# Filler matrix products added on the tensor engine around start-up and around the RMS-norm reductions of the final, mix-post and FFN-post norms

A Trainium2 kernel in raw Bass, reviewed for correctness before it was run.

## The reference

~~~python
import jax, jax.numpy as jnp
from jax import lax
import numpy as np
import math
D_MODEL = 1024
BATCH = 1
SEQ = 512
DEPTH = 2
MLA_HEADS = 8
MLA_NOPE = 64
MLA_ROPE = 32
MLA_V = 64
Q_LORA = 384
KV_LORA = 256
MLA_WIDTH = MLA_HEADS * MLA_V
DIL_PAIRS = ((128, 1), (512, 4), (2048, 16))
DIL_GROUPS = 3
DIL_HEADS = 8
DIL_HD = 64
DIL_WIDTH = DIL_HEADS * DIL_HD
ROT_DIM = DIL_HD // 4
MIX_WIDTH = MLA_WIDTH + DIL_WIDTH
ROPE_THETA = 500000.0
Q_BLOCK = 128
EPS = 1e-6
IN_SPLITS = (Q_LORA, KV_LORA, MLA_ROPE, MLA_WIDTH, 3 * DIL_GROUPS * DIL_WIDTH, DIL_WIDTH)
IN_WIDTH = Q_LORA + KV_LORA + MLA_ROPE + MLA_WIDTH + 3 * DIL_GROUPS * DIL_WIDTH + DIL_WIDTH
def rms_norm(x, g):
    xf = x.astype(jnp.float32)
    y = xf * lax.rsqrt(jnp.mean(xf * xf, axis=-1, keepdims=True) + EPS)
    return (y * g.astype(jnp.float32)).astype(x.dtype)
def rope_tables(seq, dim):
    inv = 1.0 / (ROPE_THETA ** (jnp.arange(0, dim, 2, dtype=jnp.float32) / dim))
    ang = jnp.arange(seq, dtype=jnp.float32)[:, None] * inv[None, :]
    return jnp.cos(ang), jnp.sin(ang)
def apply_rope(x, cos, sin):
    xf = x.astype(jnp.float32)
    x1, x2 = jnp.split(xf, 2, axis=-1)
    c = cos[:, None, :]
    s = sin[:, None, :]
    return jnp.concatenate([x1 * c - x2 * s, x1 * s + x2 * c], axis=-1).astype(x.dtype)
def partial_rope(x, cos, sin):
    return jnp.concatenate([apply_rope(x[..., :ROT_DIM], cos, sin), x[..., ROT_DIM:]], axis=-1)
def mla_attention(c_q, c_kv, k_r, q_norm_g, kv_norm_g, w_uq, w_ukv, cos, sin):
    B, S, _ = c_q.shape
    q = (rms_norm(c_q, q_norm_g) @ w_uq).reshape(B, S, MLA_HEADS, MLA_NOPE + MLA_ROPE)
    q_nope = q[..., :MLA_NOPE]
    q_rope = apply_rope(q[..., MLA_NOPE:], cos, sin)
    kv = (rms_norm(c_kv, kv_norm_g) @ w_ukv).reshape(B, S, MLA_HEADS, MLA_NOPE + MLA_V)
    k_nope = kv[..., :MLA_NOPE]
    v = kv[..., MLA_NOPE:]
    k_rope = apply_rope(k_r[:, :, None, :], cos, sin)[:, :, 0, :]
    scale = (MLA_NOPE + MLA_ROPE) ** -0.5
    nb = S // Q_BLOCK
    qn_b = q_nope.reshape(B, nb, Q_BLOCK, MLA_HEADS, MLA_NOPE).swapaxes(0, 1)
    qr_b = q_rope.reshape(B, nb, Q_BLOCK, MLA_HEADS, MLA_ROPE).swapaxes(0, 1)
    def block(args):
        qn, qr = args
        s = (jnp.einsum('bqhd,bkhd->bhqk', qn, k_nope).astype(jnp.float32)
             + jnp.einsum('bqhr,bkr->bhqk', qr, k_rope).astype(jnp.float32)) * scale
        p = jax.nn.softmax(s, axis=-1)
        return jnp.einsum('bhqk,bkhd->bqhd', p.astype(v.dtype), v)
    o = lax.map(block, (qn_b, qr_b))
    return o.swapaxes(0, 1).reshape(B, S, MLA_WIDTH)
def to_strided(t, d):
    B, S = t.shape[:2]
    rest = t.shape[2:]
    return t.reshape(B, S // d, d, *rest).swapaxes(1, 2).reshape(B * d, S // d, *rest)
def from_strided(t, B, d):
    L = t.shape[1]
    rest = t.shape[2:]
    return t.reshape(B, d, L, *rest).swapaxes(1, 2).reshape(B, L * d, *rest)
def banded_attention(q, k, v, half):
    N, L, H, Dh = q.shape
    nb = -(-L // half)
    Lp = nb * half
    pad = Lp - L
    qp = jnp.pad(q, ((0, 0), (0, pad), (0, 0), (0, 0))).reshape(N, nb, half, H, Dh)
    def key_windows(t):
        tp = jnp.pad(t, ((0, 0), (half, pad + half), (0, 0), (0, 0))).reshape(N, nb + 2, half, H, Dh)
        return jnp.concatenate([tp[:, :-2], tp[:, 1:-1], tp[:, 2:]], axis=2)
    kw = key_windows(k)
    vw = key_windows(v)
    qpos = jnp.arange(Lp).reshape(nb, half)
    kpos = (jnp.arange(nb)[:, None] - 1) * half + jnp.arange(3 * half)[None, :]
    valid = ((jnp.abs(qpos[:, :, None] - kpos[:, None, :]) <= half)
             & (kpos[:, None, :] >= 0) & (kpos[:, None, :] < L))
    s = jnp.einsum('nbqhd,nbkhd->nbhqk', qp, kw).astype(jnp.float32) * (Dh ** -0.5)
    s = jnp.where(valid[None, :, None], s, -jnp.inf)
    m = jnp.max(s, axis=-1, keepdims=True)
    e = jnp.exp(s - m)
    l = jnp.sum(e, axis=-1, keepdims=True)
    o = jnp.einsum('nbhqk,nbkhd->nbqhd', (e / l).astype(v.dtype), vw)
    lse = (m + jnp.log(l))[..., 0]
    o = o.reshape(N, Lp, H, Dh)[:, :L]
    lse = lse.swapaxes(2, 3).reshape(N, Lp, H)[:, :L]
    return o, lse
def dilated_attention(dil_qkv, cos, sin):
    B, S, _ = dil_qkv.shape
    qkv = dil_qkv.reshape(B, S, DIL_GROUPS, 3, DIL_HEADS, DIL_HD)
    outs, lses = [], []
    for g, (window, dil) in enumerate(DIL_PAIRS):
        q = partial_rope(qkv[:, :, g, 0], cos, sin)
        k = partial_rope(qkv[:, :, g, 1], cos, sin)
        v = qkv[:, :, g, 2]
        o, lse = banded_attention(to_strided(q, dil), to_strided(k, dil), to_strided(v, dil),
                                  window // (2 * dil))
        outs.append(from_strided(o, B, dil))
        lses.append(from_strided(lse, B, dil))
    alpha = jax.nn.softmax(jnp.stack(lses, axis=0), axis=0)
    out = jnp.einsum('gbsh,gbshd->bshd', alpha, jnp.stack(outs, axis=0).astype(jnp.float32))
    return out.astype(dil_qkv.dtype).reshape(B, S, DIL_WIDTH)
def first_inputs(seed: int = 0) -> dict:
    key = jax.random.key(seed)
    ks = jax.random.split(key, 10)
    f32 = jnp.float32
    x = jax.random.normal(ks[0], (BATCH, SEQ, D_MODEL), f32)
    norm_g = 1.0 + 0.02 * jax.random.normal(ks[1], (DEPTH, D_MODEL), f32)
    w_in = jax.random.normal(ks[2], (DEPTH, D_MODEL, IN_WIDTH), f32) * D_MODEL ** -0.5
    q_norm_g = 1.0 + 0.02 * jax.random.normal(ks[3], (DEPTH, Q_LORA), f32)
    kv_norm_g = 1.0 + 0.02 * jax.random.normal(ks[4], (DEPTH, KV_LORA), f32)
    w_uq = jax.random.normal(ks[5], (DEPTH, Q_LORA, MLA_HEADS * (MLA_NOPE + MLA_ROPE)), f32) * Q_LORA ** -0.5
    w_ukv = jax.random.normal(ks[6], (DEPTH, KV_LORA, MLA_HEADS * (MLA_NOPE + MLA_V)), f32) * KV_LORA ** -0.5
    w_out = jax.random.normal(ks[7], (DEPTH, MIX_WIDTH, D_MODEL), f32) * MIX_WIDTH ** -0.5
    final_g = 1.0 + 0.02 * jax.random.normal(ks[8], (D_MODEL,), f32)
    return {"x": x, "norm_g": norm_g, "w_in": w_in, "q_norm_g": q_norm_g, "kv_norm_g": kv_norm_g,
            "w_uq": w_uq, "w_ukv": w_ukv, "w_out": w_out, "final_g": final_g}
def first_block(x, norm_g, w_in, q_norm_g, kv_norm_g, w_uq, w_ukv, w_out, final_g):
    S = x.shape[1]
    cos_m, sin_m = rope_tables(S, MLA_ROPE)
    cos_d, sin_d = rope_tables(S, ROT_DIM)
    split_points = [sum(IN_SPLITS[:i + 1]) for i in range(len(IN_SPLITS) - 1)]
    for layer in range(DEPTH):
        h = rms_norm(x, norm_g[layer])
        p = h @ w_in[layer]
        c_q, c_kv, k_r, gate_a, dil_qkv, gate_b = jnp.split(p, split_points, axis=-1)
        a = mla_attention(c_q, c_kv, k_r, q_norm_g[layer], kv_norm_g[layer],
                          w_uq[layer], w_ukv[layer], cos_m, sin_m) * jax.nn.silu(gate_a)
        b = dilated_attention(dil_qkv, cos_d, sin_d) * jax.nn.silu(gate_b)
        x = x + jnp.concatenate([a, b], axis=-1) @ w_out[layer]
    return rms_norm(x, final_g)
DEPTH_2 = 1
CHUNK = 64
N_HEADS = 16
N_KV_HEADS = 4
HEAD_DIM = 64
WINDOW = 128
WINDOW_CHUNKS = WINDOW // CHUNK
N_BUCKETS = 32
MAX_DISTANCE = 128
LRU_WIDTH = D_MODEL
LRU_BLOCKS = 16
LRU_BLOCK = LRU_WIDTH // LRU_BLOCKS
CONV_WIDTH = 4
LRU_C = 8.0
D_FF = 2816
RMS_EPS = 1e-6
Q_W = N_HEADS * HEAD_DIM
KV_W = N_KV_HEADS * HEAD_DIM
IN_W = Q_W + 2 * KV_W + 2 * LRU_WIDTH
N_BRANCHES = 2
NEG_INF = -1e30
def rms_norm_2(x, g):
    xf = x.astype(jnp.float32)
    y = xf * lax.rsqrt(jnp.mean(xf * xf, axis=-1, keepdims=True) + RMS_EPS)
    return (y * g.astype(jnp.float32)).astype(x.dtype)
def swiglu(x, w1, w3, w2):
    return (jax.nn.silu(x @ w1) * (x @ w3)) @ w2
def t5_bucket(rel):
    nb = N_BUCKETS // 2
    max_exact = nb // 2
    ret = jnp.where(rel > 0, nb, 0)
    n = jnp.abs(rel)
    nf = jnp.maximum(n, 1).astype(jnp.float32)
    large = max_exact + (jnp.log(nf / max_exact) / math.log(MAX_DISTANCE / max_exact)
                         * (nb - max_exact)).astype(jnp.int32)
    large = jnp.minimum(large, nb - 1)
    return ret + jnp.where(n < max_exact, n, large)
def band_rel_bias(table):
    kb = (WINDOW_CHUNKS + 1) * CHUNK
    i = jnp.arange(CHUNK)[:, None]
    j = jnp.arange(kb)[None, :]
    buckets = t5_bucket(j - WINDOW_CHUNKS * CHUNK - i)
    return jnp.transpose(table[buckets], (2, 0, 1))
def causal_conv(x, w, b):
    s = x.shape[1]
    xp = jnp.pad(x, ((0, 0), (CONV_WIDTH - 1, 0), (0, 0)))
    y = b
    for tap in range(CONV_WIDTH):
        y = y + xp[:, tap:tap + s] * w[tap]
    return y
def rg_lru(x, wa, ba, wx, bx, lam):
    b, s, _ = x.shape
    xf = x.astype(jnp.float32)
    xb = xf.reshape(b, s, LRU_BLOCKS, LRU_BLOCK)
    r = jax.nn.sigmoid(jnp.einsum('bshi,hij->bshj', xb, wa.astype(jnp.float32)).reshape(b, s, LRU_WIDTH) + ba)
    ig = jax.nn.sigmoid(jnp.einsum('bshi,hij->bshj', xb, wx.astype(jnp.float32)).reshape(b, s, LRU_WIDTH) + bx)
    log_a = -LRU_C * r * jax.nn.softplus(-lam.astype(jnp.float32))
    a = jnp.exp(log_a)
    u = jnp.sqrt(-jnp.expm1(2.0 * log_a)) * (ig * xf)
    def combine(c1, c2):
        a1, b1 = c1
        a2, b2 = c2
        return a1 * a2, a2 * b1 + b2
    _, h = lax.associative_scan(combine, (a, u), axis=1)
    return h.astype(x.dtype)
def swa_sink_attention(q, k, v, sinks, bias):
    b, s, _ = q.shape
    nc = s // CHUNK
    kb = (WINDOW_CHUNKS + 1) * CHUNK
    rep = N_HEADS // N_KV_HEADS
    qc = q.reshape(b, nc, CHUNK, N_KV_HEADS, rep, HEAD_DIM)
    pad = ((0, 0), (WINDOW_CHUNKS * CHUNK, 0), (0, 0))
    kp = jnp.pad(k, pad).reshape(b, nc + WINDOW_CHUNKS, CHUNK, N_KV_HEADS, HEAD_DIM)
    vp = jnp.pad(v, pad).reshape(b, nc + WINDOW_CHUNKS, CHUNK, N_KV_HEADS, HEAD_DIM)
    kband = jnp.concatenate([kp[:, w:w + nc] for w in range(WINDOW_CHUNKS + 1)], axis=2)
    vband = jnp.concatenate([vp[:, w:w + nc] for w in range(WINDOW_CHUNKS + 1)], axis=2)
    sc = jnp.einsum('bnqgrd,bnkgd->bngrqk', qc, kband).astype(jnp.float32) * (HEAD_DIM ** -0.5)
    sc = sc + bias.astype(jnp.float32).reshape(N_KV_HEADS, rep, CHUNK, kb)
    key_chunk = jnp.arange(nc)[:, None] - WINDOW_CHUNKS + jnp.arange(kb)[None, :] // CHUNK
    valid = key_chunk >= 0
    sc = jnp.where(valid[None, :, None, None, None, :], sc, NEG_INF)
    sink = jnp.broadcast_to(sinks.astype(jnp.float32).reshape(1, 1, N_KV_HEADS, rep, 1, 1),
                            sc.shape[:-1] + (1,))
    p = jax.nn.softmax(jnp.concatenate([sc, sink], axis=-1), axis=-1)[..., :-1]
    o = jnp.einsum('bngrqk,bnkgd->bnqgrd', p.astype(vband.dtype), vband)
    return o.reshape(b, s, Q_W)
def second_inputs(seed: int = 0) -> dict:
    key = jax.random.key(seed)
    ks = jax.random.split(key, 32)
    f32 = jnp.float32
    L, D = DEPTH_2, D_MODEL
    def nrm(k, shape, scale):
        return jax.random.normal(k, shape, f32) * scale
    def gain(k):
        return 1.0 + 0.05 * jax.random.normal(k, (L, D), f32)
    a0 = jax.random.uniform(ks[10], (L, LRU_WIDTH), f32, 0.9, 0.999)
    return {
        "x": jax.random.normal(ks[0], (BATCH, SEQ, D), f32),
        "ffn1_pre_g": gain(ks[1]),
        "ffn1_w1": nrm(ks[2], (L, D, D_FF), D ** -0.5),
        "ffn1_w3": nrm(ks[3], (L, D, D_FF), D ** -0.5),
        "ffn1_w2": nrm(ks[4], (L, D_FF, D), D_FF ** -0.5),
        "ffn1_post_g": gain(ks[5]),
        "mix_pre_g": gain(ks[6]),
        "w_in": nrm(ks[7], (L, D, IN_W), D ** -0.5),
        "conv_w": nrm(ks[8], (L, CONV_WIDTH, LRU_WIDTH), CONV_WIDTH ** -0.5),
        "conv_b": nrm(ks[9], (L, LRU_WIDTH), 0.02),
        "rg_a_w": nrm(ks[11], (L, LRU_BLOCKS, LRU_BLOCK, LRU_BLOCK), LRU_BLOCK ** -0.5),
        "rg_a_b": nrm(ks[12], (L, LRU_WIDTH), 0.1),
        "rg_x_w": nrm(ks[13], (L, LRU_BLOCKS, LRU_BLOCK, LRU_BLOCK), LRU_BLOCK ** -0.5),
        "rg_x_b": nrm(ks[14], (L, LRU_WIDTH), 0.1),
        "lru_lambda": jnp.log(a0) - jnp.log1p(-a0),
        "w_lru_out": nrm(ks[15], (L, LRU_WIDTH, D), LRU_WIDTH ** -0.5),
        "attn_sinks": nrm(ks[16], (L, N_HEADS), 0.5),
        "rel_bias": nrm(ks[17], (N_BUCKETS, N_HEADS), 0.5),
        "w_attn_out": nrm(ks[18], (L, Q_W, D), Q_W ** -0.5),
        "w_gate": nrm(ks[19], (L, D, N_BRANCHES * D), D ** -0.5),
        "b_gate": nrm(ks[20], (L, N_BRANCHES * D), 0.1),
        "w_o": nrm(ks[21], (L, D, D), D ** -0.5),
        "mix_post_g": gain(ks[22]),
        "ffn2_pre_g": gain(ks[23]),
        "ffn2_w1": nrm(ks[24], (L, D, D_FF), D ** -0.5),
        "ffn2_w3": nrm(ks[25], (L, D, D_FF), D ** -0.5),
        "ffn2_w2": nrm(ks[26], (L, D_FF, D), D_FF ** -0.5),
        "ffn2_post_g": gain(ks[27]),
    }
def second_block(x, ffn1_pre_g, ffn1_w1, ffn1_w3, ffn1_w2, ffn1_post_g, mix_pre_g, w_in, conv_w, conv_b,
              rg_a_w, rg_a_b, rg_x_w, rg_x_b, lru_lambda, w_lru_out, attn_sinks, rel_bias, w_attn_out,
              w_gate, b_gate, w_o, mix_post_g, ffn2_pre_g, ffn2_w1, ffn2_w3, ffn2_w2, ffn2_post_g):
    b, s, d = x.shape
    bias = band_rel_bias(rel_bias)
    splits = [Q_W, Q_W + KV_W, Q_W + 2 * KV_W, Q_W + 2 * KV_W + LRU_WIDTH]
    h = x
    for l in range(DEPTH_2):
        f = swiglu(rms_norm_2(h, ffn1_pre_g[l]), ffn1_w1[l], ffn1_w3[l], ffn1_w2[l])
        h = h + 0.5 * rms_norm_2(f, ffn1_post_g[l])
        u = rms_norm_2(h, mix_pre_g[l])
        q, k, v, xr, xg = jnp.split(u @ w_in[l], splits, axis=-1)
        xr = causal_conv(xr, conv_w[l], conv_b[l])
        hr = rg_lru(xr, rg_a_w[l], rg_a_b[l], rg_x_w[l], rg_x_b[l], lru_lambda[l])
        y_a = (hr * jax.nn.gelu(xg)) @ w_lru_out[l]
        y_b = swa_sink_attention(q, k, v, attn_sinks[l], bias) @ w_attn_out[l]
        g = jax.nn.sigmoid(u @ w_gate[l] + b_gate[l]).reshape(b, s, N_BRANCHES, d)
        merged = g[:, :, 0] * y_a + g[:, :, 1] * y_b
        h = h + rms_norm_2(merged @ w_o[l], mix_post_g[l])
        f = swiglu(rms_norm_2(h, ffn2_pre_g[l]), ffn2_w1[l], ffn2_w3[l], ffn2_w2[l])
        h = h + 0.5 * rms_norm_2(f, ffn2_post_g[l])
    return h
def setup_inputs(seed=0):
    out = dict(first_inputs(seed))
    for name, value in second_inputs(seed + 1).items():
        if name != "x":
            out[name + "_2"] = value
    return out
def reference(
    x, norm_g, w_in, q_norm_g, kv_norm_g, w_uq, w_ukv, w_out, final_g, ffn1_pre_g_2, ffn1_w1_2,
    ffn1_w3_2, ffn1_w2_2, ffn1_post_g_2, mix_pre_g_2, w_in_2, conv_w_2, conv_b_2, rg_a_w_2,
    rg_a_b_2, rg_x_w_2, rg_x_b_2, lru_lambda_2, w_lru_out_2, attn_sinks_2, rel_bias_2,
    w_attn_out_2, w_gate_2, b_gate_2, w_o_2, mix_post_g_2, ffn2_pre_g_2, ffn2_w1_2, ffn2_w3_2,
    ffn2_w2_2, ffn2_post_g_2,
):
    x = first_block(
        x, norm_g, w_in, q_norm_g, kv_norm_g, w_uq, w_ukv, w_out, final_g,
    )
    return second_block(
        x, ffn1_pre_g_2, ffn1_w1_2, ffn1_w3_2, ffn1_w2_2, ffn1_post_g_2, mix_pre_g_2, w_in_2,
        conv_w_2, conv_b_2, rg_a_w_2, rg_a_b_2, rg_x_w_2, rg_x_b_2, lru_lambda_2, w_lru_out_2,
        attn_sinks_2, rel_bias_2, w_attn_out_2, w_gate_2, b_gate_2, w_o_2, mix_post_g_2,
        ffn2_pre_g_2, ffn2_w1_2, ffn2_w3_2, ffn2_w2_2, ffn2_post_g_2,
    )
_drawn_inputs = setup_inputs
def setup_inputs(seed=0):
    import zlib
    import numpy as np
    out = dict(_drawn_inputs(seed))
    spreads = {}
    factors = {'norm_g': 8.0,
     'q_norm_g': 8.0,
     'kv_norm_g': 8.0,
     'rg_a_b_2': 3.678,
     'attn_sinks_2': 8.0,
     'ffn2_post_g_2': 3.554}
    for name, (base, spread) in spreads.items():
        noise = np.random.default_rng([zlib.crc32(name.encode()), seed]).standard_normal(out[name].shape)
        drawn = base * np.exp(spread * noise) if base else spread * noise
        out[name] = __import__('jax').numpy.asarray(drawn.astype(out[name].dtype))
    for name, factor in factors.items():
        out[name] = (out[name] * factor).astype(out[name].dtype)
    return out
~~~

## The kernel before

This version passed the check below.

Parts that the change does not touch are left out, as marked.

~~~python
from contextlib import ExitStack
import numpy as np
import concourse.bass as bass
from concourse import mybir
F32 = mybir.dt.float32
F32R = mybir.dt.float32r
BF16 = mybir.dt.bfloat16
ALU = mybir.AluOpType
ACT = mybir.ActivationFunctionType
AX = mybir.AxisListType
P = 128
S = 512
D = 1024
NT = S // P
KD = D // P
DEPTH = 2
HEADS = 8
NOPE, ROPE, HD = 64, 32, 64
QL, KVL = 384, 256
QT, KT_KV = QL // P, KVL // P
QK_MLA = NOPE + ROPE
GROUPS = 3
CW = 256
COL_CKV = QL
COL_KR = QL + KVL
COL_GA = COL_KR + ROPE
COL_DIL = COL_GA + HEADS * NOPE
COL_GB = COL_DIL + 3 * GROUPS * HEADS * HD
FF = 2816
FFC = FF // CW
QH, KVH = 16, 4
EPS = 1e-6
NEG = -1e30
MLA_SCALE = float(QK_MLA) ** -0.5
HD_SCALE = float(HD) ** -0.5
LRU_C = 8.0
VECTORS = [
# ... lines 38 to 42 left out
NVEC = sum(n for _, n in VECTORS)
FIRST = VECTORS[0][1]
# ... lines 45 to 51 left out
class Plan:
# ... lines 53 to 101 left out
    def gemm(self, key, by):
        self.unit(key, by)
        self.add_chunk(key, KD, CW, key)
    def norm(self, name, kt, copied=True):
        for k in range(kt):
            self.sq[name, k] = len(self.sq) + 1
        self.stat[name] = len(self.stat) + 1
        if copied:
            self.copied[name] = len(self.copied) + 1
    def products(self, name, kt):
        for k in range(kt):
# ... lines 113 to 117 left out
    def attention(self, name, items, between):
        start = len(self.items)
        tile = None
        for it in items:
            if it["t"] != tile:
                tile = it["t"]
                self.ntiles += 1
                if self.items and len(self.items) > start:
                    self.items[-1]["last"] = True
            it.update(n=len(self.items), tile=self.ntiles - 1, first=False, last=False)
            if len(self.items) == start or self.items[-1]["last"]:
                it["first"] = True
            self.items.append(it)
            if it["kind"] == "dil":
# ... lines 132 to 136 left out
            if len(self.items) == start + 2:
                between()
        self.items[-1]["last"] = True
        self.item_at[name] = (start, len(self.items))
DILATED_ORDER = [("q", 0), ("k", 0), ("v", 0), ("q", 1), ("k", 1), ("q", 2), ("k", 2), ("v", 1)]
RECURRENCE_ORDER = [("xr", 0), ("xr", 1), ("xr", 2), ("gates", 0), ("xr", 3), ("gates", 1), ("wk",), ("gates", 2),
                    ("wv",), ("gates", 3)]
def make_plan():
# ... lines 145 to 188 left out
    pl.products(("fin",), KD)
    plan_ffn(pl, "f1")
    pl.split(("mix",), KD)
    pl.norm(("mix",), KD)
# ... lines 193 to 223 left out
def plan_ffn(pl, f):
# ... lines 225 to 229 left out
    for i in range(FFC):
        for m in range(KD if i == FFC - 1 else 0):
            pl.event((f, "w2 bank", m))
        if i < FFC - 1:
            pl.event((f, "w2", i))
# ... lines 235 to 237 left out
    for p in range(2):
# ... lines 239 to 241 left out
        pl.last[p] = key
    pl.norm((f, "post"), KD)
def build_program(nc, a, out):
    pl = make_plan()
    ctx = ExitStack()
    with ctx:
        def sem(name):
            return ctx.enter_context(nc.semaphore(name))
# ... lines 250 to 258 left out
        X = place("X", [P, KD, S])
        UH = place("UH", [P, KD, S], F32R)
        UL = place("UL", [P, KD, S], F32R)
        WS = place("WS", [P, 2, 2048])
        WH = place("WH", [P, 2, 2048], F32R)
        WL = place("WL", [P, 2, 2048], F32R)
        prob_at = at[0]
        PR = place("PR", [P, 2, 768])
        PT = place("PT", [P, 2, 768])
        arena_at = at[0]
        ARENA = place("ARENA", [P, 21504])
        CH = place("CH", [P, 5, S], F32R, offset=prob_at)
        CL = place("CL", [P, 5, S], F32R, offset=prob_at + 10240)
        HH = place("HH", [P, 2, 2, S], F32R, offset=arena_at + 22 * 2048)
        HL = place("HL", [P, 2, 2, S], F32R, offset=arena_at + 22 * 2048 + 8192)
        TMP = place("TMP", [P, 2, S])
        SQ = place("SQ", [P, 2, S])
        RB = place("RB", [P, S])
        IDN = place("IDN", [P, P])
        ONES = place("ONES", [P, P])
        G = place("G", [P, NVEC])
        MX = place("MX", [P, 2, 16])
        NM = place("NM", [P, 2, 16])
        LS = place("LS", [P, 2, 16])
        RL = place("RL", [P, 2, 16])
        RI = place("RI", [P, 1, S])
        RC = place("RC", [P, 3, NT])
        SK = place("SK", [P, 16])
        NSK = place("NSK", [P, 16])
        SP_ = place("SP_", [P, 3, 8])
        EPSC = place("EPSC", [P, 1])
        WARM = place("WARM", [P, 32])
# ... lines 291 to 302 left out
        QM = view(o, HEADS, S)
        C5 = view(o, 5, S)
        KM = view(o + 4096, HEADS, S)
        VM = view(o + 8192, NT, S)
        KRO = VM[:, 2:3, :]
        QK = view(0, 2 * GROUPS, 2, S)
        VD = ARENA[:, 6144:6144 + 3072].rearrange("p (g t c) -> p g t c", g=GROUPS, t=NT)
        o = 2048 + 10240
        GA = view(o, NT, S)
        GB = view(o + 2048, NT, S)
        TAB = view(o + 4096, 4, S)
        MASK = place("MASK", [P, NT, 768], BF16, offset=arena_at + 4 * (o + 6144))
        RB_CKV = view(o + 6144 + NT * 384, S)
        ROT = view(o + 6144 + NT * 384 + S, 2, S)
        assert o + 6144 + NT * 384 + 3 * S <= 21504
        ROWS = PR[:, 0, 0:256].rearrange("p (a b) -> p a b", a=2)
        XIN = view(0, NT, D)
        OUT = view(8192, NT, D)
        HID = view(0, 22, S)
        F_NORM = view(0, S)
        LA = view(0, KD, S)
        LV = view(4096, KD, S)
        L2 = view(8192, KD, S)
        QS = view(12288, KD, S)
        KEVEN = view(16384, KVH, S)
        KODD = view(19456, KVH, S)
        VS = view(18432, NT, CW)
        KS = view(12288 + 6 * S, 2, S)
        RGW = view(19456, 2, KD, P)
        BIAS = view(4096, QH, 256)
        OS = view(8192, NT, D)
        G0 = view(12288, KD, S)
        G1 = view(4096, KD, S)
        MO = view(0, KD, S)
# ... lines 337 to 341 left out
        CATH = place("CATH", [P, KD, S], F32R, offset=arena_at)
        CATL = place("CATL", [P, KD, S], F32R, offset=arena_at + 4 * 4096)
# ... lines 344 to 350 left out
        XRP = PR[:, 0:2, :].rearrange("p a b -> p (a b)")[:, 0:1030].rearrange("p (a b) -> p a b", a=2)
        XC = PT[:, 0:2, :].rearrange("p a b -> p (a b)")[:, 0:1024].rearrange("p (a b) -> p a b", a=2)
        ONEHOT = PT[0:32, 0, 0:384]
        TBL = PT[0:32, 0, 384:400]
        BROW = PT[0:QH, 1, 0:384]
        BSCR = nc.dram_tensor("bias_rows", [QH, 384], F32).ap()
        BSKEW = nc.dram_tensor("bias_skewed", [QH, P, 384], F32).ap()
        PS = ctx.enter_context(nc.psum_tensor("PS", [P, 8 * S], F32))
        def bank(i, n=1):
            return PS[:, i * S:(i + n) * S]
        def pair(key):
            return bank(2 * pl.pair[key], 2).rearrange("p (a b) -> p a b", a=2)
        x_in = sem("x_in")
        identity_in = sem("identity_in")
# ... lines 365 to 372 left out
        landed = [sem("landed0"), sem("landed1")]
        const_ok = sem("const_ok")
        krope_copied = sem("krope_copied")
        w_hi = sem("w_hi")
# ... lines 377 to 385 left out
        inv_ready = sem("inv_ready")
        inv_copied = sem("inv_copied")
        f_copied = sem("f_copied")
        mul_ready = sem("mul_ready")
# ... lines 390 to 431 left out
        def chunk_source(key):
            kind = key[0]
            if kind in ("in", "ga", "q", "k", "v", "gb", "uq", "ukv", "wo"):
                L = key[1]
# ... lines 436 to 508 left out
        NORM_BANK = 4
        w2_order = [4, 5, 6, 7, 0, 1, 2, 3]
        hid0 = {"f1": 0, "f2": FFC}
        def norm_bank(name):
            return 5 if name[0] in ("ckv", "fin") else NORM_BANK
        def norm_tile(name):
            return RB_CKV if name[0] == "ckv" else RB[:, :]
# ... lines 516 to 519 left out
        def gain_of(name, k):
            if name[0] == "x":
                return col("norm_g", KD * name[1] + k)
            return col({"mix": "mix_pre_g_2", "f1": "ffn1_pre_g_2", "f2": "ffn2_pre_g_2"}[name[0]], k)
        def inverse_rms(name):
            return bank(norm_bank(name))
        block = ctx.enter_context(nc.Block())
        @block.sync
        def _(sp):
# ... lines 529 to 548 left out
            while c < len(pl.chunks):
                key = pl.chunks[c][0]
                if key[0] in ("f1", "f2"):
                    n = key[0][1]
                    load_ffn(key[0], *(a[f"ffn{n}_w{i}_2"][0] for i in (1, 3, 2)))
# ... lines 554 to 563 left out
        def _(pool):
            pool.memset(ONES[:, :], 1.0).then_inc(const_ok, 1)
            pool.memset(EPSC[:, :], EPS).then_inc(const_ok, 1)
            pool.dma_start(ONEHOT, a["bucket_onehot"]).then_inc(rel_in, 16)
            pool.dma_start(TBL, a["rel_bias_2"]).then_inc(rel_in, 16)
            pool.dma_start(SK[:, :], bass.AP(a["attn_sinks_2"].tensor, 0, [[0, P], [1, QH]])).then_inc(rel_in, 16)
            pool.dma_start(TAB, a["rotation"]).then_inc(tabs_in, 16)
            pool.dma_start(MASK[:, :, :], a["dil_mask"]).then_inc(tabs_in, 16)
# ... lines 572 to 578 left out
            pool.wait_ge(bias_out, 16)
            pool.dma_start(BSKEW, bass.AP(BSCR.tensor, 0, [[384, QH], [0, P], [1, 384]])).then_inc(bias_out, 16)
            pool.memset(KEVEN, 0.0).then_inc(const_ok, 1)
            pool.wait_ge(const_ok, 3)
            pool.memset(RGW, 0.0).then_inc(const_ok, 1)
            pool.wait_ge(const_ok, 4)
            for w, name in enumerate(("rg_a_w_2", "rg_x_w_2")):
                for b in range(2):
# ... lines 587 to 591 left out
            pool.wait_ge(act_out, pl.act_out["rg", KD - 1])
            pool.memset(KODD, 0.0).then_inc(const_ok, 1)
            pool.wait_ge(const_ok, 5)
            for s_half in range(2):
                pool.dma_start(KODD[HD:P, s_half::2, :], KS[s_half * HD:(s_half + 1) * HD, :, :]).then_inc(keys_in, 16)
            pool.wait_ge(bias_out, 32)
            pool.wait_ge(lru_h, KD)
            pool.dma_start(BIAS, bass.AP(BSKEW.tensor, 127, [[383, P], [P * 384, QH], [1, 256]])).then_inc(bias_in, 16)
        @block.tensor
        def _(pe):
            def take_pair(key):
# ... lines 603 to 607 left out
                if prev is not None:
# ... lines 609 to 612 left out
                    if "d" in pl.by[prev]:
                        pe.wait_ge(dve_out, pl.dve_out[prev])
            def three(dst, sh, sl, mh, ml, start, stop):
                nc.tensor.matmul(dst, sh, mh, start=start, stop=False, skip_group_check=True)
                nc.tensor.matmul(dst, sh, ml, start=False, stop=False, skip_group_check=True)
                return nc.tensor.matmul(dst, sl, mh, start=False, stop=stop, skip_group_check=True)
            def weights(c):
                pe.wait_ge(w_split, c + 1)
# ... lines 621 to 631 left out
                    elif new:
                        pe.wait_ge(lo_done, pl.lo[new, k])
                    for m, (c0, n) in enumerate(tiles):
                        last = three(acc[0:n, m, :], slot(WH, c, KD, CW)[:, k, c0:c0 + n],
                                     slot(WL, c, KD, CW)[:, k, c0:c0 + n], uh(k), ul(k),
                                     k == 0, k == KD - 1)
                last.then_inc(acc_ready, 1)
            def token_major(key, between=None):
                c = pl.chunk[key]
                take_pair(key)
                weights(c)
                acc = pair(key).rearrange("p a (b n) -> p (a b) n", b=2)
                for k in range(KD):
                    if between and k == 3:
                        between()
                    for t in range(NT):
                        tok = slice(t * P, (t + 1) * P)
                        last = three(acc[:, t, :], UH[:, k, tok], UL[:, k, tok], slot(WH, c, KD, CW)[:, k, :],
                                     slot(WL, c, KD, CW)[:, k, :], k == 0 and t % 2 == 0, k == KD - 1)
                last.then_inc(acc_ready, 1)
            def norm_sum(name, kt):
                b = bank(norm_bank(name))
                pe.wait_ge(sq_added, pl.sq[name, kt - 1])
                for t in range(NT):
                    ins = nc.tensor.matmul(b[:, t:t + 1], norm_tile(name)[:, t * P:(t + 1) * P], ONES[:, 0:1],
                                           start=t == 0, stop=True, skip_group_check=True)
                ins.then_inc(sum_ready, 1)
            def norm_between(name, k):
                if k == 5:
                    norm_sum(name, KD)
                if k == 7:
                    norm_spread(name)
            def norm_spread(name):
                b = bank(norm_bank(name))
                pe.wait_ge(diag_ready, pl.stat[name])
                nc.tensor.matmul(b, ONES[:, :], norm_tile(name), start=True, stop=True
                                 ).then_inc(inv_ready, 1)
            def attention(name, filler):
                n0, n1 = pl.item_at[name]
                def scores(n):
                    it = pl.items[n]
                    key = ("item", n)
                    take_pair(key)
                    acc = bank(2 * pl.pair[key], 2)
                    for c0, w, q, k in score_products(it):
                        last = nc.tensor.matmul(acc[:, c0:c0 + w], q, k, start=c0 % S == 0, stop=True,
                                                skip_group_check=True)
                    last.then_inc(acc_ready, 1)
                def turn(n):
                    it = pl.items[n]
                    pe.wait_ge(p_ready, n + 1)
                    if it["kind"] == "dil" and n > n0:
                        pe.wait_ge(pt_dve, n)
                        pe.wait_ge(pt_act, pl.pt_act[n - 1])
                    for k in range(it["blocks"]):
                        last = nc.tensor.transpose(bank(t_bank(it), 2)[:, k * P:(k + 1) * P] if it["kind"] == "dil"
                                                   else bank(t_bank(it))[:, k * P:(k + 1) * P],
                                                   PR[:, n % 2, k * P:(k + 1) * P], IDN[:, :])
                    last.then_inc(t_ready, 1)
                def values(n):
# ... lines 692 to 695 left out
                    if it["first"]:
# ... lines 697 to 699 left out
                        if n <= n0 + 16:
                            if name[0] == "swa":
                                pe.wait_ge(dve_out, pl.dve_out[filler_of[name]])
                            else:
                                pe.wait_ge(act_out, pl.act_out[filler_of[name]])
                    acc = bank(result_banks(it))
                    for c0, b, v, start, stop in value_products(it):
                        last = nc.tensor.matmul(acc[:, c0:c0 + HD], PT[:, n % 2, b * P:(b + 1) * P], v,
                                                start=start, stop=stop, skip_group_check=True)
                    last.then_inc(pv_done, 1)
                scores(n0)
# ... lines 711 to 719 left out
            def ffn(f):
                c0 = pl.chunk[f, "w1", 0]
                def up(i, first):
                    for b, w in enumerate(("w1", "w3")):
# ... lines 724 to 733 left out
                            if first and b == 1:
                                norm_between((f, "pre"), k)
                            for m in range(2):
                                last = three(acc[:, m, :], slot(WH, c0 + b, KD, CW)[:, k, m * P:(m + 1) * P],
                                             slot(WL, c0 + b, KD, CW)[:, k, m * P:(m + 1) * P],
                                             UH[:, k, :], UL[:, k, :], k == 0, k == KD - 1)
                        last.then_inc(acc_ready, 1)
                up(0, True)
                with pe.Fori(1, FFC) as i:
                    up(i, False)
                for i in range(FFC):
                    c = pl.chunk[f, "w2", i]
                    weights(c)
                    pe.wait_ge(hl_ready, hid0[f] + i + 1)
                    order = ([(k, m) for half in (w2_order[:4], w2_order[4:]) for k in range(2) for m in half]
                             if i == 0 else [(k, m) for m in w2_order for k in range(2)])
                    for step, (k, m) in enumerate(order):
                        if i == 0 and step in (8, 10):
                            take_pair((f, "w2", step // 2 - 4))
                        last = three(bank(m), slot(WH, c, 2, D)[:, k, m * P:(m + 1) * P],
                                     slot(WL, c, 2, D)[:, k, m * P:(m + 1) * P], HH[:, i % 2, k, :],
                                     HL[:, i % 2, k, :], i == 0 and k == 0, i == FFC - 1 and k == 1)
                        if i == FFC - 1 and k == 1:
                            last.then_inc(acc_ready, 1)
                    if i < FFC - 1:
                        last.then_inc(acc_ready, 1)
                pe.wait_ge(f_copied, 1 if f == "f1" else 2)
                norm_sum((f, "post"), KD)
                norm_spread((f, "post"))
            def recurrence_gates(j):
                pe.wait_ge(rg_in, 64)
                pe.wait_ge(conv_done, j + 1)
                for m in range(2):
                    key = ("rg", 2 * j + m)
                    take_pair(key)
                    for w in range(2):
                        last = nc.tensor.matmul(pair(key)[:, w, :], RGW[:, w, 2 * j + m, :], XC[:, m, :],
                                                start=True, stop=True)
                    last.then_inc(acc_ready, 1)
            pe.wait_ge(identity_in, 16)
            pe.wait_ge(gains_in, 16)
            nc.tensor.transpose(bank(5)[:, 0:FIRST], ROWS[0:FIRST, 0, :], IDN[0:FIRST, 0:FIRST]).then_inc(small_pe, 1)
            pe.wait_ge(x_in, 16 * NT)
            for j in range(4):
                key = ("xt", j)
                take_pair(key)
                for m in range(2):
                    for r in range(NT):
                        last = nc.tensor.transpose(pair(key)[:, m, r * P:(r + 1) * P],
                                                   XIN[:, r, (2 * j + m) * P:(2 * j + m + 1) * P], IDN[:, :])
                last.then_inc(acc_ready, 1)
            pe.wait_ge(const_ok, 2)
            for L in range(DEPTH):
                feature_major(("in", L, 0), new=("x", L))
                if L == 0:
                    pe.wait_ge(consts_in, 16 * vector_dmas)
                    for i in range(2):
                        n = min(P, NVEC - i * P)
                        last = nc.tensor.transpose(bank(5 + i)[:, 0:n], ROWS[0:n, i, :], IDN[0:n, 0:n])
                    last.then_inc(small_pe, 1)
                    pe.wait_ge(rel_in, 48)
                    nc.tensor.matmul(bank(7)[0:QH, 0:384], TBL, ONEHOT, start=True, stop=True).then_inc(small_pe, 1)
                feature_major(("in", L, 1), norm=("x", L))
                feature_major(("in", L, 2), ((0, P), (COL_KR - NOPE - 2 * CW, QK_MLA)))
                token_major(("ga", L, 0))
                norm_sum(("cq", L), QT)
                norm_sum(("ckv", L), KT_KV)
                def spread_c():
                    norm_spread(("cq", L))
                    norm_spread(("ckv", L))
                token_major(("ga", L, 1), spread_c)
                for u in range(4):
                    key = ("uq", L, u)
                    c = pl.chunk["uq", L, u // 2]
                    take_pair(key)
                    weights(c)
                    for m in range(2):
                        c0 = (u % 2 * 2 + m) * QK_MLA
                        for k in range(QT):
# ... lines 813 to 843 left out
                pe.wait_ge(act_out, pl.act_out["uk", L, 1])
                pe.wait_ge(krope_copied, L + 1)
                pe.wait_ge(act_out, pl.act_out["uv", L, 1])
                attention(("mla", L), lambda: token_major(("gb", L, 0)))
                for hh in range(2):
                    for w, g in DILATED_ORDER:
                        if w == "v":
                            token_major(("v", L, hh, g))
                        else:
                            feature_major((w, L, hh, g))
                    pe.wait_ge(rope_done, pl.rope["k", L, hh, 2])
                    attention(("dil", L, hh), lambda: token_major(("v", L, hh, 2)))
                for j in range(4):
                    key = ("cat", L, j)
                    if j in (0, 2):
                        name = ("dil", L, 1) if j else ("mla", L)
                        pe.wait_ge(o_used, pl.items[pl.item_at[name][1] - 1]["tile"] + 1)
                    take_pair(key)
                    src = GA if j < 2 else GB
                    for m in range(2):
                        f0 = (2 * (j % 2) + m) * P
                        for t in range(NT):
                            last = nc.tensor.transpose(pair(key)[:, m, t * P:(t + 1) * P], src[:, t, f0:f0 + P],
                                                       IDN[:, :])
                    last.then_inc(acc_ready, 1)
                for j in range(4):
                    feature_major(("wo", L, j), new=("cat", L) if j == 0 else None)
            norm_sum(("fin",), KD)
            norm_spread(("fin",))
            ffn("f1")
            for key in RECURRENCE_ORDER:
                if key[0] == "gates":
                    recurrence_gates(key[1])
                elif key[0] == "wv":
                    token_major(key)
                else:
                    feature_major(key, new=("mix",) if key == ("xr", 0) else None,
                                  norm=("mix",) if key == ("xr", 1) else None)
            for j in range(3):
                feature_major(("wq", j))
            for j in range(4):
                feature_major(("xg", j))
            pe.wait_ge(dve_out, pl.dve_out["wq", 2])
            pe.wait_ge(keys_in, 64)
            attention(("swa",), lambda: feature_major(("wq", 3)))
            for j in range(8):
                feature_major(("gate", j))
                if j < 4:
                    pe.wait_ge(o_used, pl.ntiles)
                    key = ("catb", j)
                    take_pair(key)
                    for m in range(2):
                        for t in range(NT):
                            f0 = (2 * j + m) * P
                            last = nc.tensor.transpose(pair(key)[:, m, t * P:(t + 1) * P], OS[:, t, f0:f0 + P],
                                                       IDN[:, :])
                    last.then_inc(acc_ready, 1)
            for j in range(4):
                feature_major(("yb", j), new=("catb",) if j == 0 else None)
            for j in range(4):
                feature_major(("ya", j), new=("z",) if j == 0 else None)
            for j in range(4):
                feature_major(("mo", j), new=("merged",) if j == 0 else None)
            norm_sum(("mixpost",), KD)
            norm_spread(("mixpost",))
            ffn("f2")
            for j in range(KD // 2):
                key = ("out", j)
                pe.wait_ge(x_new, 2 * KD + 2 * (j + 1))
                if j >= 2:
                    pe.wait_ge(act_out, pl.act_out["out", j - 2])
                for m in range(2):
                    for t in range(NT):
                        last = nc.tensor.transpose(pair(key)[:, m, t * P:(t + 1) * P],
                                                   X[:, 2 * j + m, t * P:(t + 1) * P], IDN[:, :])
                last.then_inc(acc_ready, 1)
        @block.scalar
        def _(act):
            step = [0]
            def link(ins):
                step[0] += 1
                ins.then_inc(act_step, 1)
                act.wait_ge(act_step, step[0])
            def hi_of_chunk(c):
                if c >= len(pl.chunks):
                    return
                _, kt, n, _ = pl.chunks[c]
                act.wait_ge(landed[c % 2], 16 * (c // 2 + 1))
                if c >= 2:
                    act.wait_ge(acc_ready, pl.acc[pl.chunks[c - 2][3]])
                if pl.chunks[c][0][0] == "ukv":
                    for k in range(kt):
                        ins = nc.scalar.activation(halves_apart(WH, c, k), halves_together(WS, c, k), ACT.Copy)
# ... lines 937 to 947 left out
            def rms(name, width):
                act.wait_ge(sum_ready, pl.stat[name])
                nc.scalar.activation(rms_columns(name), bank(norm_bank(name))[:, 0:NT], ACT.Sqrt,
                                     bias=EPSC[:, 0:1], scale=1.0 / width).then_inc(std_ready, 1)
            def hi_of_gained(name, k, after):
                act.wait_ge(*after)
                nc.scalar.activation(UH[:, k, :], X[:, k, :], ACT.Copy, scale=gain_of(name, k)).then_inc(hi_done, 1)
            def from_token_major(key, dst, func):
                ready(key)
                acc = pair(key).rearrange("p a (b n) -> p (a b) n", b=2)
                for t in range(NT):
                    ins = nc.scalar.activation(dst[:, t, :], acc[:, t, :], func, scale=RC[:, 2, t:t + 1])
                took(key, ins)
            def copy_inverse(name):
                act.wait_ge(inv_ready, pl.stat[name])
                dst = RI[:, 0, :] if before_products(name) else RB[:, :]
                nc.scalar.activation(dst, inverse_rms(name), ACT.Copy).then_inc(inv_copied, 1)
            tables = [0]
            def table(func):
                c = tables[0]
                tables[0] += 1
                nc.scalar.activation(WARM[:, c:c + 1], EPSC[:, 0:1], func)
            def hi_of_products(name, kt, dst):
                for k in range(kt):
                    act.wait_ge(mul_ready, pl.mul[name, k])
                    nc.scalar.activation(dst(k), TMP[:, (pl.mul[name, k] - 1) % 2, :], ACT.Copy
                                         ).then_inc(hi_done, 1)
            def took(key, ins):
# ... lines 976 to 978 left out
            def exp_of_item(n):
# ... lines 980 to 982 left out
                if n >= 2:
                    act.wait_ge(t_ready, n - 1)
                sc = bank(2 * pl.pair["item", n], 2)
                heads = 2 if kind == "swa" else 1
                w = it["blocks"] * P // heads
# ... lines 988 to 1005 left out
            def attention(name, filler):
# ... lines 1007 to 1011 left out
                for n in range(n0, n1):
# ... lines 1013 to 1016 left out
                    if pl.items[n]["kind"] == "dil":
                        act.wait_ge(t_ready, n + 1)
                        if n >= 2:
                            act.wait_ge(pv_done, n - 1)
                        nc.scalar.activation(PT[:, n % 2, S:], bank(5)[:, 0:2 * P], ACT.Copy).then_inc(pt_act, 1)
            def ffn(f):
                for k in range(KD):
                    hi_of_gained((f, "pre"), k,
                                 (fin_done, k + 1) if f == "f1" else (x_new, KD + k + 1))
                squares((f, "pre"), lambda k: X[:, k, :], range(KD))
                table(ACT.Sqrt)
# ... lines 1028 to 1041 left out
                def hidden_hi(i):
# ... lines 1043 to 1045 left out
                    nc.scalar.activation(HH[:, i % 2, :, :], HID[:, 2 * i:2 * i + 2, :], ACT.Copy).then_inc(hh_ready, 1)
                up(0, True)
                hidden_hi(0)
                with act.Fori(1, FFC) as i:
# ... lines 1050 to 1053 left out
                table(ACT.Sqrt)
                squares((f, "post"), lambda k: bank(w2_order[k]), range(KD), lambda k: (acc_ready, pl.acc[f, "w2 bank", k]))
                rms((f, "post"), D)
                copy_inverse((f, "post"))
                hi_of_chunk(pl.chunk[f, "w2", FFC - 1] + 2)
            nc.scalar.dma_start(IDN[:, :], a["identity"]).then_inc(identity_in, 16)
            at_row = 0
            n_dma = 0
# ... lines 1062 to 1075 left out
            assert n_dma == vector_dmas + 1
            act.wait_ge(const_ok, 2)
            for L in range(DEPTH):
                if L == 0:
# ... lines 1080 to 1163 left out
            rms(("fin",), D)
            ffn("f1")
            for k in range(KD):
                hi_of_gained(("mix",), k, (x_new, k + 1))
# ... lines 1168 to 1209 left out
            for j in range(8):
                key = ("gate", j)
                hi_of_chunk(pl.chunk[key] + 2)
                act.wait_ge(dve_out, pl.dve_out[key])
                dst = G0 if j < 4 else G1
                for m in range(2):
                    g = dst[:, 2 * (j % 4) + m, :]
                    ins = nc.scalar.activation(g, g, ACT.Sigmoid, bias=col("b_gate_2", 2 * j + m))
                ins.then_inc(gates_ready, 1)
# ... lines 1219 to 1258 left out
        def _(dve):
# ... lines 1260 to 1290 left out
            def inverse(name):
# ... lines 1292 to 1294 left out
                tt(norm_tile(name).rearrange("p (t q) -> p t q", t=NT),
                   IDN[:, :].unsqueeze(1).broadcast_to([P, NT, P]), rc.unsqueeze(2).broadcast_to([P, NT, P]),
                   ALU.mult).then_inc(diag_ready, 1)
            def normed(name, kt, src, gain, hi, lo):
# ... lines 1299 to 1314 left out
            def lo_of_gained(name, k):
                dve.wait_ge(hi_done, pl.hi[name, k])
                nc.vector.scalar_tensor_tensor(out=UL[:, k, :], in0=X[:, k, :], scalar=gain_of(name, k),
                                               in1=UH[:, k, :].bitcast(F32), op0=ALU.mult, op1=ALU.subtract
                                               ).then_inc(lo_done, 1)
            def by_rms(key, dst, src=None):
                ready(key)
                src = pair(key) if src is None else src
                tt(dst, src, RI[0:src.shape[0]].broadcast_to([src.shape[0], src.shape[1], S]), ALU.mult
                   ).then_inc(dve_out, 1)
            def rotate(view_, rows, table, mask, tmp, done, at_):
# ... lines 1326 to 1337 left out
            def maxima(n):
                it = pl.items[n]
                tp, kind, h = it["tile"] % 2, it["kind"], it["h"]
                ready(("item", n))
                sc = bank(2 * pl.pair["item", n], 2)
                if kind == "mla":
                    link(nc.vector.reduce_max(MX[:, tp, h:h + 1], sc[:, 0:S], AX.X))
# ... lines 1345 to 1364 left out
            def untransposed(n):
# ... lines 1366 to 1370 left out
                w = min(it["blocks"], NT) * P
                nc.vector.tensor_copy(PT[:, n % 2, 0:w], bank(b)[:, 0:w]).then_inc(pt_dve, 1)
            def results(it):
                n, t, tp, kind = it["n"], it["t"], it["tile"] % 2, it["kind"]
# ... lines 1375 to 1383 left out
                inv = RL[:, tp, 0:h].rearrange("p (h o) -> p h o", o=1).broadcast_to([P, h, HD])
                acc = (bank(6, 2) if kind == "swa" else bank(6 + it["tile"] % 2))[:, 0:h * HD]
                acc = acc.rearrange("p (h d) -> p h d", h=h)
                if kind == "swa":
# ... lines 1388 to 1399 left out
            def attention(name, filler=None):
# ... lines 1401 to 1413 left out
                results(pl.items[n1 - 1])
            def post(name, src, gain, first, then):
                inverse(name)
                dve.wait_ge(inv_copied, pl.copied[name])
                def scaled(k):
                    if first + k > 1:
# ... lines 1420 to 1432 left out
            def ffn(f, post_gain, then):
# ... lines 1434 to 1440 left out
                def up(i, first):
# ... lines 1442 to 1444 left out
                    if first:
                        dve.wait_ge(inv_copied, pl.copied[f, "pre"])
                    else:
                        dve.wait_ge(hid_ready, i + hid0[f])
# ... lines 1449 to 1472 left out
                n = 1 if f == "f1" else 2
                nc.vector.tensor_copy(F_NORM, bank(NORM_BANK)).then_inc(f_copied, 1)
                dve.wait_ge(f_copied, n)
                add_squares((f, "post"), 1, KD)
# ... lines 1477 to 1479 left out
            dve.wait_ge(small_pe, 1)
            nc.vector.tensor_copy(G[:, 0:FIRST], bank(5)[:, 0:FIRST]).then_inc(small_dve, 1)
            for j in range(4):
                key = ("xt", j)
# ... lines 1484 to 1517 left out
            for L in range(DEPTH):
# ... lines 1519 to 1527 left out
                lo_of_chunk(c0 + 2)
                dve.wait_ge(inv_copied, pl.copied["x", L])
                for j in range(2):
                    by_rms(("in", L, j), C5[:, 2 * j:2 * j + 2, :])
# ... lines 1532 to 1644 left out
            lo_of_chunk(pl.chunk["xr", 0] + 2)
            dve.wait_ge(inv_copied, pl.copied["mix",])
            take_xr(0)
            convolve(0)
# ... lines 1649 to 1764 left out
INPUTS = ["x", "norm_g", "w_in", "q_norm_g", "kv_norm_g", "w_uq", "w_ukv", "w_out", "final_g", "ffn1_pre_g_2",
# ... lines 1766 to 1769 left out
def kernel(**inputs):
# ... lines 1771 to 1775 left out
    aps = {name[3:]: nc.dram_tensor(name, v.shape, mybir.dt.from_np(v.dtype), kind="ExternalInput").ap()
           for name, v in arrays.items()}
    out = nc.dram_tensor("out_0", (1, S, D), F32, kind="ExternalOutput").ap()
# ... lines 1779 to 1782 left out
~~~

## The change

The tensor engine idles while the other engines finish squares, square roots and reciprocals, and its clock gate then drops it to half rate. The change adds `idle_products`, which multiplies the identity by a block of ones and throws the result away, so that the array stays busy through those gaps. The products write to bank 7 where it is free. In the FFN tail, where all eight banks hold `w2` results, they write to a column range of bank 4 after its contents have been copied to `F_NORM`.

~~~diff
--- before.py
+++ after.py
@@ -655,8 +655,11 @@
                 for t in range(NT):
                     ins = nc.tensor.matmul(b[:, t:t + 1], norm_tile(name)[:, t * P:(t + 1) * P], ONES[:, 0:1],
                                            start=t == 0, stop=True, skip_group_check=True)
                 ins.then_inc(sum_ready, 1)
+            def idle_products(dst, n):
+                for _ in range(n):
+                    nc.tensor.matmul(dst, IDN[:, :], ONES[:, :], start=True, stop=True, skip_group_check=True)
             def norm_between(name, k):
                 if k == 5:
                     norm_sum(name, KD)
                 if k == 7:
@@ -757,10 +760,16 @@
                             last.then_inc(acc_ready, 1)
                     if i < FFC - 1:
                         last.then_inc(acc_ready, 1)
                 pe.wait_ge(f_copied, 1 if f == "f1" else 2)
+                aside = bank(NORM_BANK)[:, 2 * P:3 * P]
+                idle_products(aside, 6)
                 norm_sum((f, "post"), KD)
+                idle_products(aside, 5)
                 norm_spread((f, "post"))
+                if f == "f1":
+                    pe.wait_ge(inv_copied, pl.copied[f, "post"])
+                    idle_products(aside, 16)
             def recurrence_gates(j):
                 pe.wait_ge(rg_in, 64)
                 pe.wait_ge(conv_done, j + 1)
                 for m in range(2):
@@ -772,8 +781,10 @@
                     last.then_inc(acc_ready, 1)
             pe.wait_ge(identity_in, 16)
             pe.wait_ge(gains_in, 16)
             nc.tensor.transpose(bank(5)[:, 0:FIRST], ROWS[0:FIRST, 0, :], IDN[0:FIRST, 0:FIRST]).then_inc(small_pe, 1)
+            pe.wait_ge(const_ok, 2)
+            idle_products(bank(7)[:, 0:P], 14)
             pe.wait_ge(x_in, 16 * NT)
             for j in range(4):
                 key = ("xt", j)
                 take_pair(key)
@@ -781,9 +792,9 @@
                     for r in range(NT):
                         last = nc.tensor.transpose(pair(key)[:, m, r * P:(r + 1) * P],
                                                    XIN[:, r, (2 * j + m) * P:(2 * j + m + 1) * P], IDN[:, :])
                 last.then_inc(acc_ready, 1)
-            pe.wait_ge(const_ok, 2)
+            idle_products(bank(7)[:, 0:P], 20)
             for L in range(DEPTH):
                 feature_major(("in", L, 0), new=("x", L))
                 if L == 0:
                     pe.wait_ge(consts_in, 16 * vector_dmas)
@@ -867,10 +878,13 @@
                                                        IDN[:, :])
                     last.then_inc(acc_ready, 1)
                 for j in range(4):
                     feature_major(("wo", L, j), new=("cat", L) if j == 0 else None)
+            idle_products(bank(7)[:, 0:P], 14)
             norm_sum(("fin",), KD)
+            idle_products(bank(7)[:, 0:P], 11)
             norm_spread(("fin",))
+            idle_products(bank(7)[:, 0:P], 16)
             ffn("f1")
             for key in RECURRENCE_ORDER:
                 if key[0] == "gates":
                     recurrence_gates(key[1])
@@ -903,10 +917,13 @@
             for j in range(4):
                 feature_major(("ya", j), new=("z",) if j == 0 else None)
             for j in range(4):
                 feature_major(("mo", j), new=("merged",) if j == 0 else None)
+            idle_products(bank(7)[:, 0:P], 13)
             norm_sum(("mixpost",), KD)
+            idle_products(bank(7)[:, 0:P], 8)
             norm_spread(("mixpost",))
+            idle_products(bank(7)[:, 0:P], 20)
             ffn("f2")
             for j in range(KD // 2):
                 key = ("out", j)
                 pe.wait_ge(x_new, 2 * KD + 2 * (j + 1))
~~~

## The check

The check is the build for the chip, then a run in the instruction-level simulator with its race detector on. The run must end, and the outputs must be finite and agree with the reference within bounds. The ways it can end:

A. it passes
B. a data race: two accesses to the same memory (SBUF, PSUM or DRAM) that nothing orders, a PSUM bank conflict among them
C. a semaphore race: a wait that different increments can meet, or an increment or clear that is not ordered with a wait and can change what the wait sees
D. deadlock or hang: instructions wait on each other for ever, whether the build finds the cycle, the simulator stops, or the run times out
E. NaN or inf turns up in an output or on the way
F. wrong values: finite, but they differ from the reference by more than the check allows
G. a read of memory that was never written or still holds another tile's data, or an access out of bounds
H. the build refuses the kernel: no space, an operand or instruction that the hardware rules do not allow, or a check of the builder such as low-precision accumulation
I. the chip stops the program with an error

## The review, before the run

The new products carry no semaphore increments, so every existing count stands. What can break is what they read, which bank they write, and the two waits that were moved or added.

**Operands.** `IDN` is covered by `pe.wait_ge(identity_in, 16)`. `ONES` is covered by `pe.wait_ge(const_ok, 2)`, now placed before the first call. The two increments come from the first two pool memsets, which wait on nothing. The third increment (`KEVEN`) comes after `bias_out`, so it cannot stand in for them. Shapes are [128,128] by [128,128] into 128 fp32 columns, which fits one bank. The result is all ones, so it is finite.

**Bank 7 at start-up.** The 14 and then 20 products come before the bias matmul into `bank(7)[0:QH, 0:384]`. That matmul is on the same engine and has `start=True`. No reader of bank 7 exists yet. Safe.

**Bank 7 around `fin`.** The last earlier readers are the results of the dilated attention, in `bank(6 + it["tile"] % 2)`. The tensor engine passed `pe.wait_ge(o_used, ...)` for the last tile before `("cat", L, 2)`. The `fin` norm lives in bank 5 and the `wo` pairs in banks 0–3. Safe.

**Bank 7 around `mixpost`.** `pe.wait_ge(o_used, pl.ntiles)` in the gate loop covers the sliding-window results in `bank(6, 2)`. The norm is in bank 4. The first `w2` product into bank 7 starts afresh. Safe.

**The added wait.** `pe.wait_ge(inv_copied, pl.copied[f, "post"])` follows `norm_spread`, whose `inv_ready` is all that `copy_inverse` needs beyond earlier work. There is no cycle. It also orders the last 16 products behind the ScalarE read of bank 4. Safe.

**Bank 4, first six products in `ffn`.** They follow `f_copied`, so VectorE's copy of bank 4 is finished. ScalarE also reads all of bank 4 for the first square (`bank(w2_order[0])`). Previously `norm_sum` covered that read through `sq_added`; the six products run before that wait. They are safe only if VectorE consumes square 0 before the `F_NORM` copy. The later call `add_squares((f, "post"), 1, KD)` suggests that square 0 is added earlier, but those lines are left out.

**Bank 4, five products between `norm_sum` and `norm_spread`.** This is the place that deserves the least trust. The last matmul of `norm_sum` raises `sum_ready`. ScalarE wakes on it and runs `rms`, which reads `bank(norm_bank(name))[:, 0:NT]`, that is bank 4, columns 0–3, all partitions.

The tensor engine goes straight on to `idle_products(aside, 5)`, which writes bank 4, columns 256–383, all partitions. Its next wait is `diag_ready`, inside `norm_spread`, after the five products. Nothing orders the products against ScalarE's read.

At 128 columns and 2.4 GHz each product takes at least 53 ns, so the five last over 260 ns and start as ScalarE is released. The columns are disjoint, so the values survive: `start=True` clears written-bits, not data.

The bank is the unit that matters, however. The Trainium skill's PSUM page says a TensorE write and a ScalarE read in one bank and quadrant collide even at different columns, and that semaphores must guard by bank. The original code waits for `diag_ready` before touching bank 4 again. The `fin` and `mixpost` sites avoid the problem by using another bank. The fault occurs in `ffn("f1")` and again in `ffn("f2")`.

**Numerics and written-bits.** `norm_sum` restarts bank 4 at `t == 0`, and `norm_spread` overwrites the whole bank with `start=True`. No open accumulation group is cut, because the `w2` group in bank 4 has ended. Wrong values are unlikely.

The remaining doubt is whether the detector works by bank or by byte. By byte, the five products are clean and only the first six are in question.

A 0.25, B 0.68, C 0.01, D 0.01, E 0.01, F 0.01, G 0.01, H 0.01, I 0.01

Forecast: B

## The result

The version failed with a data race.

~~~text
PsumBankConflict: PSUM bank conflict (core 0): Activation READ(PS) and the earlier PE WRITE(PS) both use PSUM bank 4, partitions 0-31, and nothing orders them: the earlier instruction is PE instruction #7334 and engine Activation is only synchronized with PE instructions through #7329. Two engines may not access one 2048-byte PSUM bank within the same 32-partition quadrant at the same time, reads included and whether or not their bytes overlap (here partitions 0-127 on PE and 0-127 on Activation): the bank is one single-ported RAM per partition and the hardware does not arbitrate. On trn2 the NEFF runs to completion and NRT reports TRAINIUM_NC_ERROR_TYPE_PSUM_COLLISION (NRT_EXEC_COMPLETED_WITH_ERR, code 1004), a colliding read can return corrupted data and a colliding Activation or DVE write is mostly dropped; measured for every pairing of a PE write, an Activation read or write and a DVE read or write in one block, clean across quadrants and across banks. Order the two with a semaphore wait, or put them on different banks. (neuron-cc's scheduler fences such pairs, in a pass concourse does not run; Tile serializes the accesses to each PSUM bank.)
Prior Instruction I-7840 :  PE Matmult out=[dt.float32@PS_set+2304:[[4096, 128], [1, 128]]] in=[dt.float32@ONES_66_set:[[128, 128], [1, 128]], dt.float32@IDN_65_set:[[128, 128], [1, 128]]] start_tensor_calc=True stop_tensor_calc=True tile_size=(128, 128) tile_position=(0, 0) 
Current Instruction I-12297 : ACT Activation wait:S[sum_ready]>=9 out=[dt.float32@RC_73_set:[[12, 128], [1, 4]]] in=[dt.float32@PS_set+2048:[[4096, 128], [1, 4]], dt.float32@EPSC_77_set:[[1, 128], [1, 1]], 0.0009765625, 0] func=ActivationFunctionType.Sqrt  update:S[std_ready]++1
~~~

## The repair

A later version passed the same check. Against the failing version:

~~~diff
--- before.py
+++ after.py
@@ -758,19 +758,18 @@
                                      HL[:, i % 2, k, :], i == 0 and k == 0, i == FFC - 1 and k == 1)
                         if i == FFC - 1 and k == 1:
                             last.then_inc(acc_ready, 1)
                     if i < FFC - 1:
                         last.then_inc(acc_ready, 1)
                 pe.wait_ge(f_copied, 1 if f == "f1" else 2)
                 aside = bank(NORM_BANK)[:, 2 * P:3 * P]
                 idle_products(aside, 6)
                 norm_sum((f, "post"), KD)
-                idle_products(aside, 5)
                 norm_spread((f, "post"))
                 if f == "f1":
                     pe.wait_ge(inv_copied, pl.copied[f, "post"])
                     idle_products(aside, 16)
             def recurrence_gates(j):
                 pe.wait_ge(rg_in, 64)
                 pe.wait_ge(conv_done, j + 1)
                 for m in range(2):
                     key = ("rg", 2 * j + m)
~~~

## Why

The fault is the call `idle_products(aside, 5)` in the tail of `ffn`, together with its target `aside = bank(NORM_BANK)[:, 2 * P:3 * P]`. `NORM_BANK` is 4, and bank 4 also holds the norm sums that ScalarE is about to read.

**Order of events**
1. The four matmuls of `norm_sum((f, "post"), KD)` write columns 0–3 of bank 4. The last one carries `ins.then_inc(sum_ready, 1)`.
2. ScalarE's `rms` waits with `act.wait_ge(sum_ready, pl.stat[name])`. It then reads `bank(norm_bank(name))[:, 0:NT]`, which is bank 4, columns 0–3.
3. The tensor engine does not stop after step 1. It goes straight on to the five products, which write bank 4, columns 256–383. Its next wait, `pe.wait_ge(diag_ready, pl.stat[name])`, is inside `norm_spread`, after them.

Steps 2 and 3 may therefore run at the same time. `sum_ready` orders ScalarE behind the last matmul of `norm_sum` and behind nothing later.

**The message fits in every number**
- The write is at `PS_set+2304`. Bank 4 begins at 4 × 512 = 2048, and 2048 + 2 × 128 = 2304, which is `aside`. The read is at `PS_set+2048`, four columns wide.
- The writer's inputs are `ONES` and `IDN`, the operands of `idle_products`.
- The reader is a `Sqrt` with scale 0.0009765625 = 1/1024, so its width is `D`.
- ScalarE is synchronized with the tensor engine through #7329, and the conflicting write is #7334. The difference is five. That makes #7329 the last matmul of `norm_sum` and #7330 to #7334 the five products, of which the fifth is named.
- The wait is `sum_ready>=9`. Counting `norm_sum` calls on the tensor engine gives three per layer over two layers (x, cq, ckv), then `fin`, then the pre norm of `f1`, then its post norm. The ninth is `("f1", "post")`.

The columns are disjoint, but the checker compares bank and 32-partition quadrant, "whether or not their bytes overlap". Both sides cover partitions 0–127.

**The repair**

It deletes the one line `idle_products(aside, 5)`. The tensor engine's next access to bank 4 is then the matmul in `norm_spread`, behind `diag_ready`. VectorE raises that in `inverse`, whose input is the result of the ScalarE `Sqrt`. The exact wait inside `inverse` is on a line left out, but the repaired version passes with this order. This removes the overlapping access itself, so it is a cure. The cost is that the gap between the sum and the spread goes unfilled again.

Under this check, the passing run also clears everything the repair leaves in place. That covers the six products after `f_copied`, the sixteen after `inv_copied`, the products in bank 7 at start-up and around `fin` and `mixpost`, and the moved `const_ok` wait. None of these has anything to do with the fault.

**Not settled**

The failing run stopped at `f1`. The same line also runs in `ffn("f2")`, and the same conflict is expected there, but no run shows it. Keeping the filler would need another target for the five products, or a wait before them that follows ScalarE's read. By the text of the change all eight banks hold `w2` results there, and bank 4 is the one shown copied out, so no free bank is shown, and no such variant is run.

## On a chip

Yes, it can do harm on a chip: the Trainium skill's PSUM page says a TensorE write and a ScalarE read in one bank and quadrant are not arbitrated, that the run ends with status 1004, that disjoint columns do not prevent this, and that colliding reads mostly get wrong data, with less of it wrong for footprints smaller than a whole bank; the read here is four columns wide. Here a bad read would corrupt the RMS statistics of the FFN output. This rests on that page and the missing order in the code; whether the two overlap in time in this kernel was not measured.

## The review in hindsight

The forecast was right, in both letter and place. The deciding step was to ask what the tensor engine does after raising `sum_ready`: "Its next wait is `diag_ready`, inside `norm_spread`, after the five products. Nothing orders the products against ScalarE's read." Taking the bank, not the column, as the unit then turned disjoint columns into a conflict.

Two doubts were left open, and the runs close both. "The remaining doubt is whether the detector works by bank or by byte" is answered by the message, which compares bank and quadrant. The first six products were called safe only under a condition on left-out lines. The repaired version keeps them and passes, so the detector found them ordered against ScalarE's first square; the wait that does it is on left-out lines.

The review's clearance of the bank 7 sites and of the wait on `inv_copied` is also borne out by that run.

## What to carry to other kernels

When work is added to one engine after the instruction that signals a semaphore, the consumer released by that signal may run beside the new work. List what the consumer reads and writes, and compare it with what the new work reads and writes, in PSUM by bank and 32-partition quadrant, not by column. Scratch columns in a bank that another engine is still reading are not free space. Before choosing another bank, check that no other engine touches it then, that it holds no data still needed, and that no accumulation group is open in it. Otherwise check that a wait which follows the read stands before the new work.
